# A change to a kernel

A Trainium2 kernel in Tile for eight cores. Each change is traced through the code before it is run; then its result is given, and at the end why.

## The inputs

From the reference program:

~~~python
D_MODEL = 1024
BATCH = 1
SEQ = 2048
DEPTH = 1
D_DN = 512
DN_HEADS = 4
DN_HEAD_DIM = 128
CONV_WIDTH = 4
CHUNK = 64
D_ATT = 512
ATT_HEADS = 8
ATT_HEAD_DIM = 64
DILATED_PATTERNS = ((128, 1), (512, 4), (2048, 16))
N_BUCKETS = 32
MAX_DISTANCE = 2048
D_MIX = D_DN + D_ATT
D_IN = 4 * D_DN + 2 * DN_HEADS + 4 * D_ATT
EPS = 1e-6
kernel_name = "hybrid_deltanet_dilated_attention_layer"
_drawn_inputs = setup_float32
def setup_float32(seed: int = 0) -> dict:
    key = jax.random.key(0)
    ks = jax.random.split(key, 11)
    x = jax.random.normal(ks[0], (BATCH, SEQ, D_MODEL), jnp.float32)
    norm_w = 1.0 + 0.1 * jax.random.normal(ks[1], (DEPTH, D_MODEL), jnp.float32)
    w_in = jax.random.normal(ks[2], (DEPTH, D_MODEL, D_IN), jnp.float32) * (D_MODEL ** -0.5)
    conv_w = jax.random.normal(ks[3], (DEPTH, CONV_WIDTH, 3 * D_DN), jnp.float32) * (CONV_WIDTH ** -0.5)
    a_log = jnp.log(jax.random.uniform(ks[4], (DEPTH, DN_HEADS), jnp.float32, minval=1.0, maxval=16.0))
    dt = jnp.exp(jax.random.uniform(ks[5], (DEPTH, DN_HEADS), jnp.float32,
                                    minval=math.log(1e-3), maxval=math.log(1e-1)))
    dt_bias = dt + jnp.log(-jnp.expm1(-dt))
    dn_norm_w = 1.0 + 0.1 * jax.random.normal(ks[6], (DEPTH, DN_HEAD_DIM), jnp.float32)
    q_norm_w = 1.0 + 0.1 * jax.random.normal(ks[7], (DEPTH, ATT_HEAD_DIM), jnp.float32)
    k_norm_w = 1.0 + 0.1 * jax.random.normal(ks[8], (DEPTH, ATT_HEAD_DIM), jnp.float32)
    rel_bias = 0.5 * jax.random.normal(ks[9], (ATT_HEADS, N_BUCKETS), jnp.float32)
    w_out = jax.random.normal(ks[10], (DEPTH, D_MIX, D_MODEL), jnp.float32) * (D_MIX ** -0.5)
    return {"x": x, "norm_w": norm_w, "w_in": w_in, "conv_w": conv_w, "a_log": a_log,
            "dt_bias": dt_bias, "dn_norm_w": dn_norm_w, "q_norm_w": q_norm_w,
            "k_norm_w": k_norm_w, "rel_bias": rel_bias, "w_out": w_out}
def setup_float32(seed=0):
    import zlib
    import numpy as np
    out = dict(_drawn_inputs(seed))
    spreads = {}
    factors = {'q_norm_w': 8.0, 'k_norm_w': 8.0}
    for name, (base, spread) in spreads.items():
        noise = np.random.default_rng([zlib.crc32(name.encode()), seed]).standard_normal(out[name].shape)
        drawn = base * np.exp(spread * noise) if base else spread * noise
        out[name] = __import__('jax').numpy.asarray(drawn.astype(out[name].dtype))
    for name, factor in factors.items():
        out[name] = (out[name] * factor).astype(out[name].dtype)
    return out
def setup_inputs():
    return {k: jnp.asarray(v).astype(jnp.bfloat16) for k, v in setup_float32(0).items()}
~~~

## The kernel

This version passes the check below.

~~~python
import math
import numpy as np
import ml_dtypes
from concourse import mybir
import concourse.bass as bass
from concourse.kernels.custom_comms.mesh import (
    tile_mesh_allgather_device,
    tile_mesh_alltoall_device,
)
from concourse.replica_groups import get_cc_xor_peer_info
BF = mybir.dt.bfloat16
F32 = mybir.dt.float32
A = mybir.AluOpType
AF = mybir.ActivationFunctionType
AX = mybir.AxisListType
ET = mybir.EngineType
G8 = [list(range(8))]
NEG = -1.0e30
DBG = False
def input_shard_spec():
    return {}
def _t5_bucket(dist):
    max_exact = 16
    d = np.maximum(dist, 1).astype(np.float64)
    large = max_exact + (np.log(d / max_exact) / math.log(2048 / max_exact) * 16).astype(np.int32)
    large = np.minimum(large, 31)
    return np.where(dist < max_exact, dist, large).astype(np.int32)
def _consts():
    i = np.arange(128)
    I, J = i[:, None], i[None, :]
    parts = {}
    parts["ident"] = (I == J) * 1.0
    parts["nident"] = (I == J) * -1.0
    parts["flip"] = (I + J == 127) * 1.0
    parts["tri"] = (I <= J) * 1.0
    parts["gt"] = (I > J) * 1.0
    parts["ones"] = np.ones((128, 128))
    parts["mnat"] = np.where(J >= I, NEG, 0.0)
    parts["mtr"] = np.where(J < I, -NEG, 0.0)
    parts["blk16"] = (I // 16 == J // 16) * 1.0
    parts["blk64"] = (I // 64 == J // 64) * 1.0
    parts["ipack"] = (I % 16 == np.arange(16)[None, :]) * 1.0
    for b in (16, 32, 64):
        c = np.arange(64)[None, :]
        parts[f"lm{b}"] = (((I // b) % 2 == 0) & (I // (2 * b) == c // b)) * 1.0
    u = np.arange(144)[None, :]
    parts["sel3"] = (u == 16 * (I % 8) + 15) * 1.0
    u = np.arange(132)[None, :]
    parts["sel2"] = (u == 4 * (I % 32) + 3) * 1.0
    parts["m3"] = (I // 8 == np.arange(16)[None, :]) * 1.0
    parts["m2"] = (I // 32 == np.arange(4)[None, :]) * 1.0
    row = (I % 64 < 24) * 1.0
    parts["gsel"] = np.where(I < 64, 1.0, -1.0) * row * (I % 8 == np.arange(8)[None, :])
    parts["rowp"] = np.where(I >= 64, 1.0, 0.0) * row * np.ones((1, 128))
    parts["pm12"] = -1.0 * ((I % 64) // 8 >= np.arange(1, 3)[None, :])
    parts["nid"] = -1.0 * (I == np.arange(16)[None, :])
    offs, cols, o = {}, [], 0
    for k, v in parts.items():
        offs[k] = (o, v.shape[1])
        cols.append(v)
        o += v.shape[1]
    big = np.concatenate(cols, 1).astype(ml_dtypes.bfloat16)
    t = np.arange(384)
    oh = np.zeros((33, 6, 384))
    for p, r in enumerate((1, 4, 16)):
        step = t - 127
        ok = (step >= 0) & (step <= 128)
        bk = _t5_bucket(np.clip(step, 0, 128) * r)
        f = np.zeros((33, 384))
        for x in range(384):
            if ok[x]:
                f[bk[x], x] = 1.0
            else:
                f[32, x] = NEG
        oh[:, p] = f
        rv = np.zeros((33, 384))
        rv[:, :383] = f[:, 382::-1]
        rv[32, 383] = NEG
        oh[:, 3 + p] = rv
    oh = oh.reshape(33, 6 * 384).astype(ml_dtypes.bfloat16)
    flag = np.ones((8, 4), np.float32)
    flag[0] = 0.0
    odd = np.repeat((np.arange(8) % 2).astype(np.float32)[:, None], 128, 1)
    return big, offs, oh, flag, odd
def kernel(tc, ins, outs):
    nc = tc.nc
    V, S_, T_, P_ = nc.vector, nc.scalar, nc.tensor, nc.gpsimd
    big, offs, oh_np, flag_np, odd_np = _consts()
    big_d = nc.inline_tensor(big, name="cbig")
    oh_d = nc.inline_tensor(oh_np, name="conehot")
    flag_d = nc.inline_tensor(flag_np, name="cflag")
    odd_d = nc.inline_tensor(odd_np, name="codd")
    bias_d = nc.dram_tensor("bias_skew", [1, 6 * 384], BF)
    x_in, w_in = ins["x"][0], ins["w_in"][0]
    conv_w, w_out = ins["conv_w"][0], ins["w_out"][0]
    norm_w, dn_w = ins["norm_w"][0], ins["dn_norm_w"][0]
    qn_w, kn_w = ins["q_norm_w"][0], ins["k_norm_w"][0]
    from contextlib import ExitStack
    with ExitStack() as es:
        pool = es.enter_context(tc.sbuf_pool(name="main", bufs=1))
        pp = es.enter_context(tc.psum_pool(name="ps", bufs=2))
        es1 = es.enter_context(ExitStack())
        s1 = es1.enter_context(tc.sbuf_pool(name="s1", bufs=1))
        wk = es1.enter_context(tc.sbuf_pool(name="wk1", bufs=2))
        esb = es.enter_context(ExitStack())
        s1b = esb.enter_context(tc.sbuf_pool(name="s1b", bufs=1, side="right"))
        wkb = esb.enter_context(tc.sbuf_pool(name="wk1b", bufs=2, side="right"))
        def pa(shape, dt=F32):
            return pp.tile(shape, dt, tag="a", bufs=4, name="pa")
        def pd(shape, dt=F32):
            return pp.tile(shape, dt, tag="d", bufs=4, name="pd")
        dbg_n = [0]
        def dbg(name, ap):
            if not DBG:
                return
            sh = list(ap.shape)
            d = nc.dram_tensor("dbg_" + name, sh, ap.dtype)
            nc.sync.dma_start(out=d[tuple(slice(None) for _ in sh)], in_=ap)
        pid = nc.sync.partition_id()
        pidv = nc.vector.partition_id()
        x_sb = s1.tile([128, 2, 1024], BF, name="x_sb")
        xr = pool.tile([128, 2, 1024], BF, name="xr")
        x_h = s1.tile([4, 1024], BF, name="x_h")
        flag = pool.tile([128, 1], F32, name="flag")
        V.memset(flag[:], 0.0)
        crow = s1.tile([128, 128], BF, name="crow")
        V.memset(crow[:], 0.0)
        relb = pool.tile([33, 1], BF, name="relb")
        V.memset(relb[:], 1.0)
        odd = pool.tile([128, 1], F32, name="odd")
        NW, DNW, QNW, KNW = 48, 56, 57, 58
        nc.sync.dma_start(out=x_sb[:], in_=x_in[bass.ds(pid * 256, 256), :].rearrange("(t p) d -> p t d", p=128))
        cb = pool.tile([128, big.shape[1]], BF, name="cb")
        S_.dma_start(out=cb[:, 0:128], in_=big_d[:, 0:128])
        S_.dma_start(out=cb[:, 128:], in_=big_d[:, 128:])
        nc.sync.dma_start(out=x_h[:], in_=x_in[bass.ds(((pid + 7) & 7) * 256 + 252, 4), :])
        nc.sync.dma_start(out=crow[0:48, :], in_=conv_w.rearrange("t (c p) -> (t c) p", p=128))
        S_.dma_start(out=crow[NW:NW + 8, :], in_=norm_w.rearrange("(c p) -> c p", p=128))
        S_.dma_start(out=crow[DNW:DNW + 1, :], in_=dn_w.unsqueeze(0))
        nc.sync.dma_start(out=flag[0:4], in_=flag_d[bass.ds(pid, 1), :].rearrange("o c -> c o"))
        nc.sync.dma_start(out=relb[0:32], in_=ins["rel_bias"][bass.ds(pid, 1), :].rearrange("o c -> c o"))
        nc.sync.dma_start(out=odd[:], in_=odd_d[bass.ds(pid, 1), :].rearrange("o c -> c o"))
        def C(k):
            o, n = offs[k]
            return cb[:, o:o + n]
        alog = pool.tile([128, 8], BF, name="alog")
        for j in range(2):
            P_.dma_start(out=crow[QNW:QNW + 1, 64 * j:64 * j + 64], in_=qn_w.unsqueeze(0))
            P_.dma_start(out=crow[KNW:KNW + 1, 64 * j:64 * j + 64], in_=kn_w.unsqueeze(0))
        P_.dma_start(out=alog[:, 0:4], in_=ins["a_log"][0].partition_broadcast(128))
        P_.dma_start(out=alog[:, 4:8], in_=ins["dt_bias"][0].partition_broadcast(128))
        oh = s1b.tile([33, 6 * 384], BF, name="oh")
        wr = w_in.rearrange("(k p) c -> p k c", p=128)
        w_ba = s1.tile([128, 8, 8], BF, name="w_ba")
        W = {}
        for nm, c0 in (("q", 0), ("k", 512), ("v", 1024), ("z", 1536), ("ga", 3592), ("av", 3080), ("aq", 2056), ("ak", 2568)):
            W[nm] = (s1b if nm[0] in "agz" else s1).tile([128, 8, 512], BF, name="w_" + nm)
            if nm[0] == "a":
                continue
            nc.sync.dma_start(out=W[nm][:], in_=wr[:, :, c0:c0 + 512])
            if nm == "v":
                nc.sync.dma_start(out=oh[:], in_=oh_d[:, :])
            if nm == "q":
                nc.sync.dma_start(out=w_ba[:], in_=wr[:, :, 2048:2056])
        kc = pool.tile([128, 8], F32, name="kc")
        V.memset(kc[:, 0:1], 1e-6)
        V.memset(kc[:, 2:3], math.log(0.125))
        V.memset(kc[:, 3:4], 1.0)
        V.memset(kc[:, 4:5], 0.0)
        EPS, ONE, ZERO = kc[:, 0:1], kc[:, 3:4], kc[:, 4:5]
        ss = pool.tile([128, 3], F32, name="ss")
        V.memset(ss[:], 1.0)
        hT = s1b.tile([128, 8, 260], BF, name="hT")
        cols = pool.tile([128, 64], F32, name="cols")
        dg = s1.tile([128, 48, 128], BF, name="dg")
        sendA = s1.tile([128, 8, 528], BF, name="sendA")
        recvA = pool.tile([128, 8, 528], BF, name="recvA")
        sendV = s1.tile([128, 8, 256], BF, name="sendV")
        recvV = pool.tile([128, 8, 256], BF, name="recvV")
        sendZ = s1b.tile([128, 8, 256], BF, name="sendZ")
        recvZ = pool.tile([128, 8, 256], BF, name="recvZ")
        sendB = s1b.tile([128, 8, 256], BF, name="sendB")
        recvB = pool.tile([128, 8, 256], BF, name="recvB")
        sendQ = s1b.tile([64, 8, 256], BF, name="sendQ")
        sendK = s1b.tile([64, 8, 256], BF, name="sendK")
        Qa = pool.tile([128, 2048], BF, name="Qa")
        Ka = pool.tile([128, 2048], BF, name="Ka")
        idn = C("ident")
        rhsF = [pool.tile([128, 8, 128], BF, name=f"rhsF{k}") for k in range(2)]
        for k in range(2):
            P_.tensor_copy(rhsF[k][0:64], C("gsel")[0:64].unsqueeze(2).to_broadcast([64, 8, 128]))
        LT = pool.tile([128, 3, 128], BF, name="LT")
        for k in range(2):
            P_.tensor_copy(LT[64:128, k], C("rowp")[64:128])
        P_.tensor_scalar(LT[:, 2], C("rowp"), -1.0, None, A.mult)
        pm12 = pool.tile([128, 2], F32, name="pm12")
        P_.tensor_copy(pm12[:], C("pm12"))
        with tc.manual_schedule(engines={ET.Activation}):
            S_.preload_act_table_set("natural_log_exp_and_others")
            j0 = s1.tile([128, 1024], BF, name="j0")
            for t in range(2):
                S_.activation(j0[:], x_sb[:, t], AF.Square, accum_out=ss[:, t:t + 1])
            j3 = s1.tile([4, 1024], BF, name="j3")
            V.tensor_tensor(j3[:], x_h[:], x_h[:], A.mult)
            V.reduce_sum(ss[0:4, 2:3], j3[:], axis=AX.X)
            rs = pool.tile([128, 3], F32, name="rs")
            S_.activation(rs[:], ss[:], AF.Ln, bias=EPS, scale=1.0 / 1024)
            S_.activation(rs[:], rs[:], AF.Exp, scale=-0.5)
            pc = pd([128, 128], BF)
            T_.transpose(pc[:], crow[:], idn)
            V.tensor_copy(cols[:], pc[:, 0:64])
            xs = s1.tile([128, 2, 1024], BF, name="xs")
            xhs = s1.tile([4, 1024], BF, name="xhs")
            with tc.high_priority():
                V.tensor_tensor(rs[0:4, 2:3], rs[0:4, 2:3], flag[0:4], A.mult)
                for t in range(2):
                    V.tensor_scalar(xs[:, t], x_sb[:, t], rs[:, t:t + 1], None, A.mult)
                V.tensor_scalar(xhs[:], x_h[:], rs[0:4, 2:3], None, A.mult)
                for g in range(4):
                    ph = (pd if g % 2 else pa)([128, 2, 260], BF)
                    for j in range(2):
                        ct = slice((2 * g + j) * 128, (2 * g + j) * 128 + 128)
                        for t in range(2):
                            T_.transpose(ph[:, j, 4 + 128 * t:132 + 128 * t], xs[:, t, ct], idn)
                        T_.transpose(ph[:, j, 0:4], xhs[:, ct], idn[0:4, 0:4])
                    for j in range(2):
                        kt = 2 * g + j
                        sc = cols[:, NW + kt:NW + kt + 1]
                        if g % 2:
                            S_.activation(hT[:, kt], ph[:, j], AF.Copy, scale=sc)
                        else:
                            V.tensor_scalar(hT[:, kt], ph[:, j], sc, None, A.mult)
            ea = pool.tile([128, 4], F32, name="ea")
            S_.activation(ea[:], alog[:, 0:4], AF.Exp)
            for c in range(12):
                for tap in range(4):
                    i = 12 * tap + c
                    e = (0, 1, 2, 1)[tap]
                    if e == 0:
                        S_.activation(dg[:, i], idn, AF.Copy, scale=cols[:, i:i + 1])
                    else:
                        (V if e == 1 else P_).tensor_scalar(dg[:, i], idn, cols[:, i:i + 1], None, A.mult)
            P_.memset(Ka[64:128], 0.0)
            P_.memset(Ka[64:80], 1.0)
            P_.memset(Qa[64:128], 0.0)
            pb = pd([128, 2, 8])
            for t in range(2):
                for kt in range(8):
                    T_.matmul(pb[:, t], hT[:, kt, 4 + 128 * t:132 + 128 * t], w_ba[:, kt], start=kt == 0, stop=kt == 7)
            arg = pool.tile([128, 2, 8], F32, name="arg")
            V.tensor_scalar(arg[:, :, 0:4], pb[:, :, 0:4], -1.0, None, A.mult)
            V.tensor_tensor(arg[:, :, 4:8], pb[:, :, 4:8], alog[:, 4:8].unsqueeze(1).to_broadcast([128, 2, 4]), A.add)
            ab = pool.tile([128, 2, 8], F32, name="ab")
            S_.activation(ab[:], arg[:], AF.Abs)
            S_.activation(ab[:], ab[:], AF.Exp, scale=-1.0)
            S_.activation(ab[:], ab[:], AF.Ln, bias=ONE)
            sp = pool.tile([128, 2, 8], F32, name="sp")
            V.scalar_tensor_tensor(sp[:], arg[:], 0.0, ab[:], A.max, A.add)
            gb = pool.tile([128, 4, 2, 4], F32, name="gb")
            V.tensor_scalar(gb[:, 0], sp[:, :, 0:4], -1.0, None, A.mult)
            V.scalar_tensor_tensor(gb[:, 1], sp[:, :, 4:8], -1.0, ea[:].unsqueeze(1).to_broadcast([128, 2, 4]), A.mult, A.mult)
            def proj(w, c, n0, out):
                for kt in range(8):
                    T_.matmul(out, w[:, kt, c * 128:c * 128 + 128], hT[:, kt, 1 + n0:260], start=kt == 0, stop=kt == 7)
            def conv_pair(w, pr, base):
                u = wk.tile([128, 2, 259], BF, name="u")
                for j in range(2):
                    pj = pa([128, 259])
                    proj(w, 2 * pr + j, 0, pj[:])
                    if j:
                        S_.activation(u[:, j], pj[:], AF.Copy)
                    else:
                        V.tensor_copy(u[:, j], pj[:])
                c = pd([128, 2, 256])
                for j in range(2):
                    for i in range(4):
                        T_.matmul(c[:, j], dg[:, 12 * i + base + 2 * pr + j], u[:, j, i:i + 256], start=i == 0, stop=i == 3)
                return c
            def dup(t, pr, off):
                d = t[:, 4 * pr:4 * pr + 4, off:off + 256].rearrange("p (j u) f -> p u j f", u=2)
                return d[:, 0], d[:, 1]
            pss = pd([128, 2, 2, 4])
            for a, nm in enumerate(("q", "k")):
                for pr in range(2):
                    c = conv_pair(W[nm], pr, 4 * a)
                    d0, d1 = dup(sendA, pr, 256 * a)
                    S_.activation(d0, c[:], AF.Silu)
                    P_.tensor_copy(d1, d0)
                    sq = wk.tile([128, 2, 256], BF, name="sq")
                    V.tensor_tensor(sq[:], d0, d0, A.mult)
                    for j in range(2):
                        for t in range(2):
                            T_.matmul(pss[:, a, t, 2 * pr + j:2 * pr + j + 1], sq[:, j, 128 * t:128 * t + 128], C("ones")[:, 0:1], start=True, stop=True)
            S_.preload_act_table_set("natural_log_exp_and_others")
            lnr = pool.tile([128, 2, 8], F32, name="lnr")
            S_.activation(lnr[:], pss[:].rearrange("p a t h -> p a (t h)"), AF.Ln, bias=EPS)
            for a in range(2):
                V.tensor_scalar(gb[:, 2 + a].rearrange("p t h -> p (t h)"), lnr[:, a], -0.5, -0.5 * math.log(128.0) if a == 0 else 0.0, A.mult, A.add)
            hl = pool.tile([128, 4, 2, 2, 4], BF, name="hl")
            V.tensor_copy(hl[:, :, 0], gb[:])
            V.tensor_tensor(hl[:, :, 1], gb[:], hl[:, :, 0], A.subtract)
            payv = sendA[:, :, 512:528].rearrange("p (h u) (t v) -> p u v t h", u=2, t=2)
            for u in range(2):
                V.tensor_copy(payv[:, u], hl[:].rearrange("p a b t h -> p (a b) t h"))
            tile_mesh_alltoall_device(tc, recvA[:], sendA[:], replica_groups=G8)
            for pr in range(2):
                c = conv_pair(W["v"], pr, 8)
                d0, d1 = dup(sendV, pr, 0)
                S_.activation(d0, c[:], AF.Silu)
                P_.tensor_copy(d1, d0)
                if pr == 0:
                    S_.dma_start(out=W["aq"][:], in_=wr[:, :, 2056:2568])
            tile_mesh_alltoall_device(tc, recvV[:], sendV[:], replica_groups=G8)
        es1.close()
        es2 = es.enter_context(ExitStack())
        pool0 = pool
        pool = es2.enter_context(tc.sbuf_pool(name="s2", bufs=1, reuse_waits="tile"))
        ident, flip, tri, gt, ones = C("ident"), C("flip"), C("tri"), C("gt"), C("ones")
        def bc1(ap, n):
            return ap.unsqueeze(1).to_broadcast([128, n, ap.shape[-1]])
        def bc2(ap, n):
            return ap.unsqueeze(2).to_broadcast([128, ap.shape[1], n])
        def mm(*a, **k):
            T_.matmul(*a, **k)
        Yd = pool0.tile([128, 8, 128], BF, name="Yd")
        Ydr = pool0.tile([128, 8, 128], BF, name="Ydr")
        Ya = [pool0.tile([64, 8, 128], BF, name=f"Ya{x}") for x in range(2)]
        bias = pool0.tile([128, 6, 256], BF, name="bias")
        bT, bN = bias[:, 0:3], bias[:, 3:6]
        half = (pidv & 1) * 4
        st = {}
        clk = [0.0]
        later = []
        def defer(ns, fn):
            later.append((clk[0] + ns, fn))
        def tick(ns):
            clk[0] += ns
            while True:
                due = [e for e in later if e[0] <= clk[0]]
                if not due:
                    return
                later.remove(due[0])
                due[0][1]()
        def halves(t, pr, lo):
            v = t[lo:lo + 64, 4 * pr:4 * pr + 4, :].rearrange("p (j u) f -> p u j f", u=2)
            return v[:, 0], v[:, 1]
        def proj_g(w, c, out):
            for kt in range(8):
                mm(out, w[:, kt, c * 128:c * 128 + 128], hT[:, kt, 4:260], start=kt == 0, stop=kt == 7)
                if kt % 2:
                    yield 262
        def g_z():
            for t in range(2):
                pj = pa([128, 4, 128])
                for kt in range(8):
                    mm(pj[:], hT[:, kt, 4 + 128 * t:132 + 128 * t], W["z"][:, kt], start=kt == 0, stop=kt == 7)
                    yield 213
                d = sendZ[:, :, 128 * t:128 * t + 128].rearrange("p (h u) f -> p u h f", u=2)
                S_.activation(d[:, 0], pj[:], AF.Silu)
                P_.tensor_copy(d[:, 1], d[:, 0])
            tile_mesh_alltoall_device(tc, recvZ[:], sendZ[:], replica_groups=G8)
        def g_ga():
            S_.dma_start(out=W["ak"][:], in_=wr[:, :, 2568:3080])
            S_.dma_start(out=W["av"][:], in_=wr[:, :, 3080:3592])
            for pr in range(2):
                pj = pa([128, 2, 256])
                for j in range(2):
                    yield from proj_g(W["ga"], 2 * pr + j, pj[:, j])
                for u, d in enumerate(halves(sendB, pr, 64)):
                    S_.activation(d, pj[64 * u:64 * u + 64], AF.Silu)
            S_.preload_act_table_set("natural_log_exp_and_others")
            st["nle"] = True
        def g_bias():
            brow = s1b.tile([1, 6 * 384], BF, name="brow")
            for k in range(0, 6 * 384, 512):
                w = min(512, 6 * 384 - k)
                pbk = pa([1, 512])
                mm(pbk[:, 0:w], relb[:], oh[:, k:k + w], start=True, stop=True)
                S_.activation(brow[:, k:k + w], pbk[:, 0:w], AF.Copy)
                yield 213
            nc.sync.dma_start(out=bias_d[:, :], in_=brow[:])
            nc.sync.dma_start(out=bias[:], in_=bass.AP(tensor=bias_d, offset=0, ap=[[1, 128], [384, 6], [1, 256]]))
        def g_qk(nm, sd, dst, col, a):
            def norm(pr, pj, sq):
                pn = pa([128, 2, 256])
                mm(pn[:], C("blk64"), sq[:], start=True, stop=True)
                ri = wkb.tile([128, 2, 256], F32, name="ri")
                S_.activation(ri[:], pn[:], AF.Ln, bias=EPS, scale=1.0 / 64)
                S_.activation(ri[:], ri[:], AF.Exp, scale=-0.5, bias=kc[:, 2:3] if a == 0 else ZERO)
                def scale():
                    for u, d in enumerate(halves(sd, pr, 0)):
                        p = slice(64 * u, 64 * u + 64)
                        V.scalar_tensor_tensor(d, pj[p], cols[p, col:col + 1], ri[p], A.mult, A.mult)
                    if pr:
                        tile_mesh_alltoall_device(tc, dst[0:64].rearrange("p (r f) -> p r f", r=8), sd[:], replica_groups=G8)
                defer(1500, scale)
            for pr in range(2):
                pj = pa([128, 2, 256])
                for j in range(2):
                    yield from proj_g(W[nm], 2 * pr + j, pj[:, j])
                sq = wkb.tile([128, 2, 256], BF, name="sq")
                S_.activation(sq[:], pj[:], AF.Square)
                defer(900, lambda pr=pr, pj=pj, sq=sq: norm(pr, pj, sq))
        def g_av():
            for pr in range(2):
                pj = pa([128, 2, 256])
                for j in range(2):
                    yield from proj_g(W["av"], 2 * pr + j, pj[:, j])
                for u, d in enumerate(halves(sendB, pr, 0)):
                    if u:
                        V.tensor_copy(d, pj[64 * u:64 * u + 64])
                    else:
                        S_.activation(d, pj[64 * u:64 * u + 64], AF.Copy)
            tile_mesh_alltoall_device(tc, recvB[:], sendB[:], replica_groups=G8)
            tick(1e6)
            esb.close()
        def tl(name, shape, dt=BF):
            return pool.tile(shape, dt, name=name)
        big3 = [128, 8, 128]
        alt = [0]
        def pq(shape, dt=F32):
            alt[0] ^= 1
            return (pd if alt[0] and "dn" in st else pa)(shape, dt)
        def dn():
            gl = pool.tile([128, 8, 8], BF, name="gl")
            V.tensor_copy(gl[:].rearrange("p v (r t) -> p v r t", t=2),
                          recvA[:, bass.ds(half, 4), 512:528].rearrange("p r (t v) -> p v r t", v=8))
            qk = pool.tile([128, 4, 512], BF, name="qk")
            V.tensor_copy(qk[:], recvA[:, bass.ds(half, 4), 0:512])
            def qTn(n):
                return qk[:, n // 2, (n % 2) * 128:(n % 2) * 128 + 128]
            def kTn(n):
                return qk[:, n // 2, 256 + (n % 2) * 128:256 + (n % 2) * 128 + 128]
            LBH, LBL, GH, GL_, LQH, LQL, LKH, LKL = range(8)
            grep = pool.tile([128, 8, 16, 8], BF, name="grep")
            V.tensor_copy(grep[:], gl[:].unsqueeze(2).to_broadcast([128, 8, 16, 8]))
            yield 700
            gr = [grep[:, v].rearrange("p a b -> p (a b)") for v in range(8)]
            pG = pd([128, 3, 128])
            idpm = cb[:, 0:256].rearrange("p (a b) -> p a b", a=2)
            T_.matmul(pG[:], gr[GH], bc1(tri, 3), start=True, stop=False)
            T_.matmul(pG[:], gr[GL_], bc1(tri, 3), start=False, stop=False)
            T_.matmul(pG[:, 0:2], gr[LKH], idpm, start=False, stop=False)
            T_.matmul(pG[:, 0:2], gr[LKL], idpm, start=False, stop=False)
            T_.matmul(pG[:, 0], gr[LBH], ident, start=False, stop=False)
            T_.matmul(pG[:, 0], gr[LBL], ident, start=False, stop=False)
            T_.matmul(pG[:, 2], gr[LQH], ident, start=False, stop=False)
            T_.matmul(pG[:, 2], gr[LQL], ident, start=False, stop=True)
            pg = pd([128, 4, 8])
            for k, terms in enumerate((
                    ((tri, GH), (tri, GL_), (ident, LBH), (ident, LBL), (ident, LKH), (ident, LKL)),
                    ((gt, GH), (gt, GL_), (ident, LKH), (ident, LKL)),
                    ((ones, GH), (ones, GL_)),
                    ((ident, LBH), (ident, LBL)))):
                for i, (m, v) in enumerate(terms):
                    T_.matmul(pg[:, k], m, gl[:, v], start=i == 0, stop=i == len(terms) - 1)
            h1 = pool.tile([128, 3, 128], BF, name="h1")
            V.tensor_copy(h1[:], pG[:])
            G2 = pool.tile([128, 3, 128], F32, name="G2")
            V.scalar_tensor_tensor(G2[:], h1[:], pm12[:, 0:1], pG[:], A.mult, A.add)
            h2 = pool.tile([128, 3, 128], BF, name="h2")
            V.tensor_copy(h2[:], G2[:])
            V.scalar_tensor_tensor(LT[0:64, 0:2], h2[0:64, 0:2], pm12[0:64, 1:2], G2[0:64, 0:2], A.mult, A.add)
            gp = pool.tile([128, 2, 128], BF, name="gp")
            V.scalar_tensor_tensor(gp[64:128], h2[64:128, 1:3], pm12[64:128, 1:2], G2[64:128, 1:3], A.mult, A.add)
            for k in range(2):
                V.tensor_tensor(rhsF[k][64:128], gp[64:128, k].unsqueeze(1).to_broadcast([64, 8, 128]),
                                C("gsel")[64:128].unsqueeze(2).to_broadcast([64, 8, 128]), A.mult)
            yield 3800
            st.update(kTn=kTn, qTn=qTn, qk=qk)
            while "nle" not in st:
                yield 1000
            eg = tl("eg", [128, 4, 8], F32)
            S_.activation(eg[:], pg[:], AF.Exp)
            beg, tail, glast, beta = (eg[:, k] for k in range(4))
            nbeg = tl("nbeg", [128, 8], F32)
            V.tensor_scalar(nbeg[:], beg, -1.0, None, A.mult)
            st.update(beg=nbeg, tail=tail, beta=beta)
            D_n, An, Ad = tl("D_n", big3), tl("An", big3), tl("Ad", big3)
            HS = [slice(0, 4), slice(4, 8)]
            pes = []
            for h, sl in enumerate(HS):
                pk = pa([128, 4, 128])
                for n in range(4):
                    mm(pk[:, n], kTn(4 * h + n), kTn(4 * h + n), start=True, stop=True)
                pes.append(pk)
            for sl in HS:
                pe = pd([128, 4, 128])
                mm(pe[:], ident, bc1(C("mnat"), 4), start=True, stop=False)
                mm(pe[:], LT[:, 0], rhsF[0][:, sl], start=False, stop=True)
                S_.activation(D_n[:, sl], pe[:], AF.Exp)
            Up = tl("Up", [128, 8, 16])
            V.tensor_copy(Up[:], bc1(C("ipack"), 8))
            yield 1000
            for pk, sl in zip(pes, HS):
                V.tensor_tensor(An[:, sl], pk[:], D_n[:, sl], A.mult)
                V.tensor_tensor(Ad[:, sl], An[:, sl], bc1(C("blk16"), 4), A.mult)
            yield 1300
            for it in range(15):
                for h, sl in enumerate(HS):
                    pu = pd([128, 4, 16])
                    for n in range(4):
                        mm(pu[:, n], Ad[:, 4 * h + n], Up[:, 4 * h + n], start=True, stop=True)
                    V.tensor_tensor(Up[:, sl], bc1(C("ipack"), 4), pu[:], A.subtract)
                    yield 262
            while "dn2" not in st:
                yield 500
            attT, qd, Bm, ktl = (st[k] for k in ("attT", "qd", "Bm", "ktl"))
            U = tl("U", big3)
            for sl in HS:
                V.tensor_tensor(
                    U[:, sl].rearrange("p n (b c) -> p n b c", c=16),
                    C("blk16").rearrange("p (b c) -> p b c", c=16).unsqueeze(1).to_broadcast([128, 4, 8, 16]),
                    Up[:, sl].unsqueeze(2).to_broadcast([128, 4, 8, 16]), A.mult)
            yield 700
            Tx, Yt = tl("Tx", big3), tl("Yt", [128, 8, 64])
            for b in (16, 32, 64):
                Uos = []
                for h, sl in enumerate(HS):
                    Uo = U[:, sl].rearrange("p n (q two b) -> p n q two b", two=2, b=b)[:, :, :, 1, :]
                    Uos.append(Uo)
                    py = pd([128, 4, 64])
                    for n in range(4):
                        mm(py[:, n], An[:, 4 * h + n], Uo[:, n], start=True, stop=True)
                    V.tensor_tensor(Yt[:, sl], py[:], bc1(C(f"lm{b}"), 4), A.mult)
                    px = pd([128, 4, 128], BF)
                    for n in range(4):
                        T_.transpose(px[:, n], U[:, 4 * h + n], ident)
                    S_.activation(Tx[:, sl], px[:], AF.Copy)
                    yield 262
                for h, sl in enumerate(HS):
                    pz = pd([128, 4, 64])
                    for n in range(4):
                        mm(pz[:, n], Tx[:, 4 * h + n], Yt[:, 4 * h + n], start=True, stop=True)
                    V.tensor_tensor(Uos[h], Uos[h], pz[:].rearrange("p n (q b) -> p n q b", b=b), A.subtract)
                    yield 262
            X, MT, RT = tl("X", [128, 8, 256]), tl("MT", big3), tl("RT", big3)
            for n in range(0, 8, 2):
                px = pd([128, 2, 256])
                for j in range(2):
                    mm(px[:, j], U[:, n + j], Bm[:, n + j], start=True, stop=True)
                S_.activation(X[:, n:n + 2], px[:], AF.Copy)
                yield 262
            for h, sl in enumerate(HS):
                pm_ = pd([128, 4, 128])
                for n in range(4):
                    mm(pm_[:, n], X[:, 4 * h + n, 128:256], ktl[:, 4 * h + n], start=True, stop=True)
                S_.activation(MT[:, sl], pm_[:], AF.Copy)
                yield 262
            S32, Sb = tl("S32", [128, 9, 128], F32), tl("Sb", [128, 9, 128])
            def chain(steps, zero):
                for n in range(steps):
                    pst = pd([128, 128])
                    z = zero and n == 0
                    mm(pst[:], ktl[:, n], X[:, n, 0:128], start=True, stop=z)
                    if z:
                        V.tensor_copy(Sb[:, 1], pst[:])
                        V.tensor_copy(S32[:, 1], pst[:])
                        yield 400
                        continue
                    mm(pst[:], MT[:, n], Sb[:, n], start=False, stop=True)
                    if n + 1 < 8:
                        V.scalar_tensor_tensor(Sb[:, n + 1], S32[:, n], glast[:, n:n + 1], pst[:], A.mult, A.add)
                    if n + 1 < steps or zero:
                        V.scalar_tensor_tensor(S32[:, n + 1], S32[:, n], glast[:, n:n + 1], pst[:], A.mult, A.add)
                    yield 480
            yield from chain(8, True)
            sta = tl("sta", [128, 8, 128], F32)
            tile_mesh_allgather_device(tc, sta[:], S32[:, 8], "R p f -> S p R f", replica_groups=G8)
            for h, sl in enumerate(HS):
                pr_ = pd([128, 4, 128])
                mm(pr_[:], ident, qd[:, sl], start=True, stop=False)
                for n in range(4):
                    mm(pr_[:, n], X[:, 4 * h + n, 128:256], attT[:, 4 * h + n], start=False, stop=n == 3)
                S_.activation(RT[:, sl], pr_[:], AF.Copy)
            zs = tl("zs", [128, 4, 256])
            V.tensor_copy(zs[:], recvZ[:, bass.ds(half, 4), :])
            yield 3500
            prev = sta[:, bass.ds((pidv + 7) & 7, 1), :].rearrange("p o f -> p (o f)")
            V.tensor_scalar(Sb[:, 0], prev, odd[:], None, A.mult)
            V.tensor_scalar(S32[:, 0], prev, odd[:], None, A.mult)
            yield 400
            yield from chain(7, False)
            oz, osq, oss = tl("oz", big3), tl("osq", big3, F32), tl("oss", [128, 8], F32)
            for h, sl in enumerate(HS):
                po = pd([128, 4, 128])
                for j in range(4):
                    n = 4 * h + j
                    mm(po[:, j], attT[:, n], X[:, n, 0:128], start=True, stop=False)
                    mm(po[:, j], RT[:, n], Sb[:, n], start=False, stop=True)
                S_.activation(osq[:, sl], po[:], AF.Square)
                V.tensor_tensor(oz[:, sl], po[:], zs[:, 2 * h:2 * h + 2].rearrange("p r (t f) -> p (r t) f", t=2), A.mult)
                V.reduce_sum(oss[:, sl], osq[:, sl], axis=AX.X)
                yield 300
            ors = tl("ors", [128, 8], F32)
            S_.activation(ors[:], oss[:], AF.Ln, bias=EPS, scale=1.0 / 128)
            S_.activation(ors[:], ors[:], AF.Exp, scale=-0.5)
            yield 1200
            yp = tl("yp", big3)
            V.tensor_tensor(yp[:], oz[:], bc2(ors[:], 128), A.mult)
            yield 1000
            pyt = pd(big3, BF)
            for n in range(8):
                T_.transpose(pyt[:, n], yp[:, n], ident)
            S_.activation(Yd[:], pyt[:], AF.Copy, scale=cols[:, DNW:DNW + 1])
            tile_mesh_alltoall_device(tc, Ydr[:], Yd[:], replica_groups=G8)
            es2.close()
            st["dn"] = True
        def dn2():
            while "beg" not in st:
                yield 1e9
            kTn, qTn, qk, nbeg, tail, beta = (st[k] for k in ("kTn", "qTn", "qk", "beg", "tail", "beta"))
            attT, qd, D_t, egr = tl("attT", big3), tl("qd", big3), tl("D_t", big3), tl("egr", big3)
            Bm, ktl, kn = tl("Bm", [128, 8, 256]), tl("ktl", big3), tl("kn", big3)
            for h in range(2):
                sl = slice(4 * h, 4 * h + 4)
                pe = pa([128, 4, 128])
                mm(pe[:], ident, bc1(C("mtr"), 4), start=True, stop=False)
                mm(pe[:], LT[:, 1], rhsF[1][:, sl], start=False, stop=True)
                S_.activation(D_t[:, sl], pe[:], AF.Exp, scale=-1.0)
                yield 430
                pq = pa([128, 4, 128])
                for n in range(4):
                    mm(pq[:, n], kTn(4 * h + n), qTn(4 * h + n), start=True, stop=True)
                defer(500, lambda pq=pq, sl=sl: V.tensor_tensor(attT[:, sl], pq[:], D_t[:, sl], A.mult))
                yield 260
                pe = pa([128, 4, 128])
                mm(pe[:], LT[:, 2], rhsF[1][:, sl], start=True, stop=True)
                S_.activation(egr[:, sl], pe[:], AF.Exp)
                defer(700, lambda h=h, sl=sl: V.tensor_tensor(
                    qd[:, sl].rearrange("p (r t) c -> p r t c", t=2),
                    qk[:, 2 * h:2 * h + 2, 0:256].rearrange("p r (t c) -> p r t c", t=2),
                    egr[:, sl].rearrange("p (r t) c -> p r t c", t=2), A.mult))
                yield 213
            pkn = pa(big3, BF)
            for n in range(8):
                T_.transpose(pkn[:, n], kTn(n), ident)
            S_.activation(kn[:], pkn[:], AF.Copy)
            yield 530
            def scales():
                for n in range(8):
                    V.tensor_scalar(ktl[:, n], kn[:, n], tail[:, n:n + 1], None, A.mult)
                    V.tensor_scalar(Bm[:, n, 128:256], kn[:, n], nbeg[:, n:n + 1], None, A.mult)
                    yield 150
            vs = tl("vs", [128, 4, 256])
            V.tensor_copy(vs[:], recvV[:, bass.ds(half, 4), :])
            yield 600
            pvn = pa(big3, BF)
            for n in range(8):
                T_.transpose(pvn[:, n], vs[:, n // 2, (n % 2) * 128:(n % 2) * 128 + 128], ident)
            yield 530
            ks = scales()
            for n in range(8):
                S_.activation(Bm[:, n, 0:128], pvn[:, n], AF.Copy, scale=beta[:, n:n + 1])
                next(ks)
                yield 200
            tick(3000)
            st.update(attT=attT, qd=qd, Bm=Bm, ktl=ktl, dn2=True)
        def tok(ap, p, n):
            if p == 0:
                return ap[:, n * 128:n * 128 + 128]
            if p == 1:
                return ap[:, (n % 4) * 512 + n // 4:(n % 4) * 512 + n // 4 + 509:4]
            return ap[:, n:n + 2033:16]
        def tok2(ap, p, n):
            if p == 0:
                return ap[:, n * 128 - 128:n * 128 + 128]
            o = (n % 4) * 512 + n // 4 - 512
            return ap[:, o:o + 1021:4]
        def g_att():
            s3 = es.enter_context(tc.sbuf_pool(name="s3", bufs=1, side="right", reuse_waits="tile"))
            wk = es.enter_context(tc.sbuf_pool(name="wk3", bufs=2, side="right", reuse_waits="tile"))
            w_o = s3.tile([128, 8, 1024], BF, name="w_o")
            nc.sync.dma_start(out=xr[:, 0], in_=x_in[bass.ds(pid * 128, 128), :])
            nc.sync.dma_start(out=xr[:, 1], in_=x_in[bass.ds(pid * 128 + 1024, 128), :])
            nc.sync.dma_start(out=w_o[:], in_=w_out.rearrange("(t p) c -> p t c", p=128))
            va = []
            for p in range(3):
                v = s3.tile([128, 16, 128], BF, name=f"va{p}")
                P_.memset(v[:, :, 64:128], 1.0)
                va.append(v)
            mx = [s3.tile([128, 16], F32, name=f"mx{p}") for p in range(3)]
            for p in range(2):
                for g in range(8):
                    yield 475
                    pmx = pa([128, 2, 256])
                    T_.matmul(pmx[:], flip, bc1(bN[:, p], 2), start=True, stop=False)
                    first = []
                    for j in range(2):
                        n = 2 * g + j
                        if n % (16 if p == 0 else 4) == 0:
                            T_.matmul(pmx[:, j, 128:256], tok(Qa, p, n), tok(Ka, p, n), start=False, stop=j == 1)
                            first.append(j)
                        else:
                            T_.matmul(pmx[:, j], tok(Qa, p, n), tok2(Ka, p, n), start=False, stop=j == 1)
                    if first:
                        V.reduce_max(mx[p][:, 2 * g:2 * g + 1], pmx[:, 0:1, 128:256], axis=AX.X)
                        V.reduce_max(mx[p][:, 2 * g + 1:2 * g + 2], pmx[:, 1:2], axis=AX.X)
                    else:
                        V.reduce_max(mx[p][:, 2 * g:2 * g + 2], pmx[:], axis=AX.X)
            for g in range(4):
                yield 475
                pmx = pa([128, 4, 128])
                T_.matmul(pmx[:], flip, bc1(bN[:, 2, 128:256], 4), start=True, stop=False)
                for j in range(4):
                    T_.matmul(pmx[:, j], tok(Qa, 2, 4 * g + j), tok(Ka, 2, 4 * g + j), start=False, stop=j == 3)
                V.reduce_max(mx[2][:, 4 * g:4 * g + 4], pmx[:], axis=AX.X)
            rh3 = s3.tile([128, 16, 16], BF, name="rh3")
            V.tensor_tensor(rh3[:], bc2(mx[2][:], 16), bc1(C("m3"), 16), A.mult)
            rh2 = s3.tile([128, 4, 4, 4], BF, name="rh2")
            V.tensor_tensor(rh2[:], mx[1][:].rearrange("p (r b) -> p r b", r=4).unsqueeze(3).to_broadcast([128, 4, 4, 4]),
                            C("m2").unsqueeze(1).unsqueeze(1).to_broadcast([128, 4, 4, 4]), A.mult)
            mj = s3.tile([128, 16], F32, name="mj")
            mb = s3.tile([128, 16], BF, name="mb")
            def joint():
                pj = pa([128, 2, 16])
                for r in range(16):
                    mm(pj[:, 0], C("sel3")[:, 15 - r:143 - r], rh3[:, r], start=r == 0, stop=r == 15)
                for r in range(4):
                    mm(pj[:, 1], C("sel2")[:, 3 - r:131 - r], rh2[:, r].rearrange("p b c -> p (b c)"), start=r == 0, stop=r == 3)
                V.tensor_tensor(mj[:], mx[0][:], pj[:, 0], A.max)
                V.tensor_tensor(mb[:], mj[:], pj[:, 1], A.max)
                def rows():
                    for b in range(4):
                        pmt = pa([1, 4, 128])
                        for n in range(4):
                            mm(pmt[:, n], mb[:, 4 * b + n:4 * b + n + 1], ident, start=True, stop=True)
                        S_.activation(Qa[64:65, 512 * b:512 * b + 512], pmt[:].rearrange("p a t -> p (a t)"), AF.Copy, scale=-1.0)
                defer(1000, rows)
            defer(1000, joint)
            rB = recvB[:].rearrange("p r f -> p (r f)")
            for p in range(3):
                for h in range(2):
                    pv = pa([128, 8, 128], BF)
                    for n in range(8):
                        T_.transpose(pv[:, n], tok(rB, p, 8 * h + n), ident)
                    yield 530
                    S_.activation(va[p][:, 8 * h:8 * h + 8, 0:64], pv[:, :, 0:64], AF.Copy)
            def to_rank0(parts):
                groups = [(i, g) for i in range(len(parts)) for g in ((range(1, 4), range(4, 8)) if i == len(parts) - 1 else (range(1, 8),))]
                with tc.collective(replica_groups=G8, shared_outs=[p[2][:] for p in parts], sems=len(groups), alternate_barrier_sems=True) as cc:
                    for arm in tc.SwitchCoreId([ET.Pool, ET.SP]):
                        rank = arm.logical % 8
                        if rank:
                            peer = get_cc_xor_peer_info(arm.logical, rank, node_id_4=arm.node_id_4)
                            for k, (i, g) in enumerate(groups):
                                if rank in g:
                                    cc.remote_dma(parts[i][2][:, rank], parts[i][3][:], remote_sem=cc.sems[k], pid=peer.peer_pid,
                                                  routing_id=peer.peer_routing_id, dma_engine_mask=peer.peer_dma_mask)
                            continue
                        cc.wait_entry_barrier(synchronizes=[])
                        for k, (i, g) in enumerate(groups):
                            x, c, oa, ow = parts[i]
                            dst = outs[0][0, 1024 * x:1024 * x + 1024, 512 * c:512 * c + 512].rearrange("(r p) d -> p r d", p=128)
                            total = sum(
                                bin(get_cc_xor_peer_info(arm.logical + r, r, node_id_4=arm.node_id_4).peer_dma_mask).count("1")
                                for r in g)
                            if g[0] == 1:
                                nc.sync.dma_start(out=dst[:, 0], in_=ow[:])
                            cc.wait_inc(cc.sems[k], total, acquire=[oa[:, g[0]:g[-1] + 1]])
                            nc.sync.dma_start(out=dst[:, g[0]:g[-1] + 1], in_=oa[:, g[0]:g[-1] + 1])
            def out_proj(x):
                if "s4" not in st:
                    st["s4"] = es.enter_context(tc.sbuf_pool(name="s4", bufs=1, reuse_waits="tile"))
                Yr = Yrs[x]
                Yc = wk.tile([128, 4, 128], BF, name="Yc")
                for u in range(2):
                    V.tensor_copy(Yc[64 * u:64 * u + 64], Yr[:].rearrange("p (t u) f -> p u t f", u=2)[:, u])
                parts, pfs = [], []
                for c in range(2):
                    pf = pq([128, 512])
                    for t in range(4):
                        T_.matmul(pf[:], Ydr[:, 2 * t + x], w_o[:, t, 512 * c:512 * c + 512], start=t == 0, stop=False)
                    pfs.append(pf)
                for c in range(2):
                    oa = st["s4"].tile([128, 8, 512], BF, name=f"oa{x}{c}")
                    ow = st["s4"].tile([128, 512], BF, name=f"ow{x}{c}")
                    for t in range(4):
                        T_.matmul(pfs[c][:], Yc[:, t], w_o[:, 4 + t, 512 * c:512 * c + 512], start=False, stop=t == 3)
                    V.tensor_tensor(ow[:], pfs[c][:], xr[:, x, 512 * c:512 * c + 512], A.add)
                    parts.append((x, c, oa, ow))
                return parts
            Yrs = []
            pend = []
            def flush(depth=1):
                while len(pend) > depth:
                    pend.pop(0)()
            for b in range(4):
                pO = (pd if "dn" in st else pa)([128, 512])
                first = [True]
                def pv_mm(out, lhsT, rhs, last=False, pO=pO, first=first):
                    mm(out, lhsT, rhs, start=first[0], stop=last, skip_group_check=True)
                    first[0] = False
                for p in range(2):
                    for jj in range(2):
                        pS = pq([128, 2, 2, 128])
                        mm(pS[:].rearrange("p a c q -> p a (c q)"), flip, bc1(bT[:, p], 2), start=True, stop=False)
                        info = []
                        for j in range(2):
                            n = 4 * b + 2 * jj + j if p == 0 else 4 * (2 * jj + j) + b
                            prev = (n > 0) if p == 0 else (b > 0)
                            info.append((n, prev))
                            for c in ((0, 1) if prev else (0,)):
                                mm(pS[:, j, c], tok(Ka, p, n - c), tok(Qa, p, n), start=False, stop=j == 1 and c == int(prev))
                        pT = wk.tile([128, 2, 2, 128], BF, name="pT", bufs=4)
                        if all(pv for _, pv in info):
                            S_.activation(pT[:], pS[:], AF.Exp)
                        else:
                            S_.activation(pT[:, :, 0], pS[:, :, 0], AF.Exp)
                            if info[1][1]:
                                S_.activation(pT[:, 1, 1], pS[:, 1, 1], AF.Exp)
                        yield 480
                        flush()
                        def pv(info=info, p=p, jj=jj, pT=pT, pO=pO, pv_mm=pv_mm):
                            for j in range(2):
                                n, prev = info[j]
                                q = 2 * jj + j
                                o = pO[:, 128 * q:128 * q + 128] if p == 0 else pO[:, q:512:4]
                                for c in ((0, 1) if prev else (0,)):
                                    pv_mm(o, va[p][:, n - c], pT[:, j, c])
                        pend.append(pv)
                        yield 260
                pS = pq([128, 16, 32])
                mm(pS[:], flip, bT[:, 2, 32 * b:32 * b + 32].unsqueeze(1).to_broadcast([128, 16, 32]), start=True, stop=False)
                for r in range(16):
                    mm(pS[:, r], tok(Ka, 2, r), Qa[:, 512 * b + r:512 * b + r + 497:16], start=False, stop=r == 15)
                pT3 = wk.tile([128, 16, 32], BF, name="pT3")
                S_.activation(pT3[:], pS[:], AF.Exp)
                yield 700
                flush()
                def fin(b=b, pT3=pT3, pO=pO, pv_mm=pv_mm):
                    for r in range(16):
                        pv_mm(pO[:, r:512:16], va[2][:, r], pT3[:, r], last=r == 15)
                    li = wk.tile([128, 512], F32, name="li")
                    lg = wk.tile([64, 512], F32, name="lg")
                    parts = 2 if b % 2 else 1
                    w = 512 // parts
                    for k in range(parts):
                        c = slice(w * k, w * k + w)
                        S_.activation(li[64:128, c], pO[64:128, c], AF.Ln)
                        S_.activation(li[64:128, c], li[64:128, c], AF.Exp, scale=-1.0)
                        (V if b == 3 else P_).tensor_tensor(lg[:, c], li[64:128, c], recvB[64:128, 2 * b:2 * b + 2].rearrange("p a c -> p (a c)")[:, c], A.mult)
                        V.tensor_tensor(Ya[b // 2][:, 4 * (b % 2):4 * (b % 2) + 4].rearrange("p a c -> p (a c)")[:, c], pO[0:64, c], lg[:, c], A.mult)
                    if b % 2:
                        Yr = wk.tile([64, 8, 128], BF, name="Yr")
                        tile_mesh_alltoall_device(tc, Yr[:], Ya[b // 2][:], replica_groups=G8)
                        Yrs.append(Yr)
                pend.append(fin)
                yield 400
                if b == 2 and "dn" in st:
                    st["op0"] = out_proj(0)
                    to_rank0(st["op0"])
                    yield 3400
            flush(0)
            while "dn" not in st:
                yield 10000
            if "op0" not in st:
                st["op0"] = out_proj(0)
                to_rank0(st["op0"])
            to_rank0(out_proj(1))
        with tc.manual_schedule(engines={ET.Activation, ET.PE, ET.DVE, ET.Pool}):
            rest = [g_ga, dn2, g_bias, lambda: g_qk("aq", sendQ, Qa, QNW, 0), lambda: g_qk("ak", sendK, Ka, KNW, 1), g_av, g_att]
            cur = [None]
            def fill(ns):
                while ns > 0:
                    if cur[0] is None:
                        if not rest:
                            return False
                        cur[0] = rest.pop(0)()
                    try:
                        v = next(cur[0])
                        ns -= v
                        tick(min(v, 3000))
                    except StopIteration:
                        cur[0] = None
                return True
            for _ in g_z():
                pass
            for t in dn():
                fill(t)
            while fill(100000):
                pass
~~~

## The check

Each version is built for the chip and then run in the instruction-level simulator with its race detector on. The run must end, and the outputs must be finite and agree with the reference within bounds. A version can fail by a data race, a semaphore race, a deadlock, NaN or inf, wrong values, a read of memory that it has not written, or a refusal by the build. The simulator fills memory that was never written with NaN and refuses most reads of bytes that still belong to an earlier tile. Tile gives a tile its slot at its first write; tiles of one tag take their slots in the order in which the code first writes them, while other ready work may be reordered; a deadlock over slots is found when the kernel is built.

## Change 1, to the kernel above

~~~diff
--- before.py
+++ after.py
@@ -412,8 +412,11 @@
                     else:
                         S_.activation(d, pj[64 * u:64 * u + 64], AF.Copy)
             tile_mesh_alltoall_device(tc, recvB[:], sendB[:], replica_groups=G8)
-            tick(1e6)
+        def g_close():
+            for _ in range(3):
+                tick(1e6)
             esb.close()
+            yield 0
         def tl(name, shape, dt=BF):
             return pool.tile(shape, dt, name=name)
         big3 = [128, 8, 128]
@@ -859,7 +862,7 @@
                 to_rank0(st["op0"])
             to_rank0(out_proj(1))
         with tc.manual_schedule(engines={ET.Activation, ET.PE, ET.DVE, ET.Pool}):
-            rest = [g_ga, dn2, g_bias, lambda: g_qk("aq", sendQ, Qa, QNW, 0), lambda: g_qk("ak", sendK, Ka, KNW, 1), g_av, g_att]
+            rest = [g_ga, g_av, dn2, g_bias, lambda: g_qk("aq", sendQ, Qa, QNW, 0), lambda: g_qk("ak", sendK, Ka, KNW, 1), g_close, g_att]
             cur = [None]
             def fill(ns):
                 while ns > 0:
~~~

### Trace

1. Hunks, in order.
 - (a) `g_av` loses `tick(1e6)` and `esb.close()`. It still touches `W["av"]`, `hT`, `sendB[0:64]`, `recvB` and tag "a".
 - (b) New generator `g_close`: three `tick(1e6)`, then `esb.close()` (pools s1b, wk1b), then `yield 0`.
 - (c) `rest` becomes ga, av, dn2, bias, aq, ak, close, att. No shape, tag or pool size changes.

2. Are `g_av`'s operands written before it runs? `W["av"]` is filled by `S_.dma_start(out=W["av"][:], in_=wr[:, :, 3080:3592])` at the head of `g_ga`, which still precedes it. Activation is scheduled manually, so the issue stands earlier, and Tile makes the matmul wait on that DMA's completion. The DMA has less time to land, so PE may stall, but no value changes. `hT` is long written.

3. Is `sendB` whole when its exchange goes out? `g_ga` writes `halves(sendB, pr, 64)` for pr 0 and 1; `g_av` writes `halves(sendB, pr, 0)` for both; the exchange follows. All 128 partitions and 8 blocks have writers. `recvB` lives in pool "main", and its readers (`rB`, `fin`) come in `g_att`. The exchange order becomes A, V, Z, B, Q, K, identical on every core because one trace serves all.

4. Does a `g_ga`/`dn` handshake break? `dn` yields 700 and 3800, that is 4500. `g_ga` gives 16 yields of 262 = 4192 and sets `st["nle"]`, so 308 ns falls into `g_av` (two yields). `dn` passes its `nle` loop and sets `beg` before its next yield. `g_av` needs 4192, so `dn2` starts after `beg` and its 1e9 wait is never taken. `dn2` sums to about 5066; after `beg`, 3668 + 5066 = 8734. `dn` has 1000 + 1300 + 30·262 = 10160 before `while "dn2" not in st`, and that loop yields 500 anyway, which keeps `fill` moving. No circle.

5. Tag "a" has 4 slots. New overlap: `pes` holds two while `g_av`'s `pj` is half accumulated, making three. During the 1000 ns gap `g_av` makes four more yields, reaching six of the eight of pr 0, so no second `pj` arises before `V.tensor_tensor(An[:, sl], pk[:], ...)` frees both `pes`. Each `pj` of `g_av` has its readers emitted right after it fills. Separate tiles mean separate banks, so the accumulation groups do not clear each other.

6. Are the deferred norms all emitted before `esb.close()`? This is the riskiest spot, because `g_av` used to supply 4192 ns of ticks. At the end of `ak`, pr 1 defers `norm` by 900; pr 0's `scale` (2400 after pr 0's end, against 2096 elapsed) is also pending.
 - First tick: `scale` of pr 0 runs; `norm` of pr 1 runs, and its `defer(1500, scale)` lands past the clock, since `clk` does not move inside the loop. One tick would therefore not suffice.
 - Second tick: `scale` of pr 1 runs, with the K exchange under `if pr:`.
 - Third tick: nothing is left.
 `for _ in range(3)` closes it. Live "a" tiles at most: two `pj` and one `pn`.

7. Both Q scales: pr 1's is due 2400 after `aq` ends, inside `ak`'s 4192. So Q's exchange still precedes K's.

8. Is `g_close` a generator, and does closing hit live users? The trailing `yield 0` makes it one; `fill` subtracts 0 and resumes it to StopIteration. The users of s1b/wk1b are ga, av, bias (`brow`), aq, ak and g_z, all emitted before. `g_att` opens s3 and wk3 on the same side afterwards with `reuse_waits="tile"`, so new tiles wait for old readers, the K exchange reading `sendK` included. The left side (s2, later s4) is untouched.

9. Activation tables: `g_av` uses only `AF.Copy`, which the Trainium skill's ScalarE page lists as filler in every set. `dn`'s Exp follows the `natural_log_exp_and_others` preload in `g_ga`. No switch is lost.

10. `g_att` now reads `Ka` sooner after the K exchange. `tok2(Ka, p, n)` simply waits on its arrival. That exchange depends only on work already emitted on every core, so a PE stall there does not hold it back.

11. Weighing: no fault found. The riskiest new access is the late `scale` reading `ri` and writing `sendK` before its pool closes, and `for _ in range(3): tick(1e6)` closes it. The internals of the collective helpers are not printed, which leaves some doubt. The forecast is a pass.

Verdict before the run: it passes the check (chance of passing: 88 in 100).

### Result

The version passed the check.

## Why change 1 passed

A near version deadlocked:

~~~text
concourse.bass_interp.DeadlockException: Deadlock detected!
Core 0, ins I-1301, BassTilePoolBoundary (release boundary of pool wk1b) from kernel.py::417 deadlocked waiting for instruction I-1349, InstTensorScalarPtr from kernel.py::393 to complete in instruction I-1301
Core 0, ins I-1301, BassTilePoolBoundary (release boundary of pool wk1b) from kernel.py::417 deadlocked waiting for instruction I-1350, InstTensorScalarPtr from kernel.py::393 to complete in instruction I-1301
Core 0, ins I-1301, BassTilePoolBoundary (release boundary of pool wk1b) from kernel.py::417 deadlocked waiting for instruction I-5310, BassTileRelease from test.py::544 to start in instruction I-1301
[cut]
~~~

From that version to this one:

~~~diff
--- before.py
+++ after.py
@@ -414,5 +414,6 @@
             tile_mesh_alltoall_device(tc, recvB[:], sendB[:], replica_groups=G8)
         def g_close():
-            tick(1e6)
+            for _ in range(3):
+                tick(1e6)
             esb.close()
             yield 0
~~~

The change could most easily have broken at `esb.close()`. The last `ak` work is deferred twice: `g_qk` defers `norm` by 900, and `norm` ends with `defer(1500, scale)`. Inside one `tick(1e6)`, `clk` moves only once, at the start. So the first tick runs pr 0's `scale` and pr 1's `norm`, and the new `scale` lands 1500 past the clock.

In `for _ in range(3):` the second tick runs that `scale`, K exchange included, and the third finds nothing. Every use of `ri` and `sendK` is then emitted before the pools close.

The near version had a single tick. Its message shows I-1301, the release boundary of pool wk1b, waiting for I-1349 and I-1350, two InstTensorScalarPtr with later ids. Line 417 there is `esb.close()`, and line 393 is the `V.scalar_tensor_tensor` in `scale`. As pr 0's `scale` runs in the single tick before the close, these are pr 1's for u = 0 and 1, reading `ri`, emitted after the boundary that must wait for them. I-5310, a BassTileRelease, is likely the release of such a tile.

The rule comes from the code and the message: a pool's release boundary waits for every user of its tiles, so a user issued behind it can deadlock. In the starting kernel, `g_av` after `ak` gave 16 yields of 262 = 4192 ns, enough for both deferrals, and `tick(1e6)` only followed. The chip was not run.

The trace in hindsight. The forecast was right. Step 6 decided it: it derived that "One tick would therefore not suffice", which the near run confirms.

Steps 6 and 7 are false in "2400 after": `norm` runs at the first tick past 900, the fourth (1048), so `scale` falls due at 2548. In step 7 it runs at 2620, and in step 6 at the first tick of `g_close`. The conclusions hold, since 2548 exceeds 2096 and stays below 4192. Step 6's "at most: two `pj`" holds in `g_close` but not before it; while `ak` starts either pr, three are live, still within four slots.

Step 4's "308 ns" is false: `fill` does not carry its overshoot over, so `fill(700)` takes three yields (786), the other 13 take 3406 of the 3800, and 394 ns falls into `g_av`. That is still two yields, so the rest of the step holds. Step 8's list of users leaves out the input stage, which writes `hT` and reads it in `proj`; that too is emitted before the close.

Step 10's "within about 0.3 µs" is false: `g_att` starts about 1.1 µs earlier in `dn`, in the second yield of the `MT` loop and no longer in `chain(8)`. The doubt over left-out collective helpers is settled for the simulator only.

To carry over. When a generator that supplied clock ticks is moved away from a pool's close, count how many nested `defer` levels are still pending and check that as many separate ticks run before the close.
